# A change to a kernel

A Trainium2 kernel in Tile. Each change is traced through the code before it is run; then its result is given, and at the end why.

## The inputs

From the reference program:

~~~python
D_MODEL = 1024
BATCH = 1
SEQ = 1024
DEPTH = 1
FOX_HEADS = 8
FOX_HEAD_DIM = 64
FOX_WIDTH = FOX_HEADS * FOX_HEAD_DIM
Q_BLOCK = 128
FORGET_BIAS_INIT = 5.0
GMLP_GROUPS = 8
GMLP_GROUP_DIM = 64
GMLP_WIDTH = GMLP_GROUPS * GMLP_GROUP_DIM
GMLP_CHUNK = 128
N_EXPERTS = 32
TOP_K = 4
D_FF = D_MODEL
SWIGLU_LIMIT = 7.0
SWIGLU_ALPHA = 1.702
MOE_BLOCK = 128
PLE_DIM = 256
LN_EPS = 1e-5
DEEPNORM_ALPHA = (2.0 * DEPTH) ** 0.25
DEEPNORM_BETA = (8.0 * DEPTH) ** -0.25
OFF_Q = 0
OFF_K = OFF_Q + FOX_WIDTH
OFF_V = OFF_K + FOX_WIDTH
OFF_F = OFF_V + FOX_WIDTH
OFF_U = OFF_F + FOX_HEADS
OFF_GV = OFF_U + GMLP_WIDTH
OFF_GA = OFF_GV + GMLP_WIDTH
OFF_GB = OFF_GA + D_MODEL
D_IN_PROJ = OFF_GB + D_MODEL
SPLIT_POINTS = (OFF_K, OFF_V, OFF_F, OFF_U, OFF_GV, OFF_GA, OFF_GB)
kernel_name = 'hybrid_fox_gmlp_moe_block'
_first_inputs = setup_inputs
_narrow_inputs = setup_inputs
~~~

The reference program's inputs, by name, type and shape:

~~~text
x: float32 [1, 1024, 1024]
p: float32 [1, 1, 1024, 256]
w_in: float32 [1, 1024, 4616]
b_in: float32 [1, 4616]
gmlp_ln_g: float32 [1, 512]
gmlp_ln_b: float32 [1, 512]
w_spatial: float32 [1, 8, 128, 128]
b_spatial: float32 [1, 8, 128]
w_branch_a: float32 [1, 512, 1024]
w_branch_b: float32 [1, 512, 1024]
w_out: float32 [1, 1024, 1024]
b_out: float32 [1, 1024]
ln1_g: float32 [1, 1024]
ln1_b: float32 [1, 1024]
w_router: float32 [1, 1024, 32]
b_router: float32 [1, 32]
w_gate_up: float32 [1, 32, 1024, 2048]
b_gate_up: float32 [1, 32, 2048]
w_down: float32 [1, 32, 1024, 1024]
b_down: float32 [1, 32, 1024]
ln2_g: float32 [1, 1024]
ln2_b: float32 [1, 1024]
w_ple: float32 [1, 256, 1024]
w_ple_gate: float32 [1, 1024, 1024]
b_ple_gate: float32 [1, 1024]
ln3_g: float32 [1, 1024]
ln3_b: float32 [1, 1024]
~~~

## The kernel

This version passes the check below. Parts that the changes do not touch are left out, as marked.

~~~python
import math
from contextlib import ExitStack
import concourse.bass as bass
import concourse.tile as tile
from concourse import mybir
from concourse.bass import ds
from concourse._compat import with_exitstack
FT = mybir.dt.float32
F16 = mybir.dt.float16
BF = mybir.dt.bfloat16
I32 = mybir.dt.int32
U32 = mybir.dt.uint32
AF = mybir.ActivationFunctionType
OP = mybir.AluOpType
AX = mybir.AxisListType
ET = mybir.EngineType
P = 128
T = 1024
D = 1024
NB = T // P
KB = D // P
E = 32
H = 8
WS = 256.0
ALPHA = 2.0 ** 0.25
SEL = 64.0
EPS = 1e-5
OFF_V, OFF_U, OFF_GV, OFF_GA, OFF_GB = 1024, 1544, 2056, 2568, 3592
WIN = [256, 232, 208, 192, 180, 176, 168, 164, 160, 156, 150, 144, 138, 134, 130, 128,
       128, 128, 126, 124, 124, 120, 118, 114, 110, 108, 104, 102, 100, 98, 92, 88]
ORDER = [0, 16, 20, 17, 6, 15, 19, 3, 28, 25, 29, 1, 30, 22, 8, 21, 9, 27, 31, 10, 26, 7, 11, 23, 2, 24, 4, 13, 18, 14,
         5, 12]
N_T8, N_T4, N_T2 = 15, 16, 4
class Pipe:
    def __init__(self):
# ... lines 36 to 41 stand in the diff
            f(*args)
    def drain(self):
        while self.q:
            self.tick()
class K:
# ... lines 47 to 51 left out
        self.ps = pool("ps", space=bass.MemoryType.PSUM)
    def t8(self, shape, dtype, name):
        return self.arena.tile(shape, dtype, tag="t8", name=name, bufs=N_T8)
    def t4(self, shape, dtype, name):
        return self.arena.tile(shape, dtype, tag="t4", name=name, bufs=N_T4)
    def t2(self, shape, dtype, name):
        return self.arena.tile(shape, dtype, tag="t2", name=name, bufs=N_T2)
    def small(self, shape, dtype, name, bufs=2):
        return self.const.tile(shape, dtype, tag=name, name=name, bufs=bufs)
    def bank(self, shape=None):
        return self.ps.tile(shape or [P, 512], FT, tag="bank", name="bank", bufs=8)
    def row(self, t, src):
        self.nc.gpsimd.dma_start(t, bass.AP(tensor=src.tensor, offset=src.offset, ap=[[0, P], [1, t.shape[-1]]]))
    def split(self, hi, lo, src, scale):
        nc = self.nc
        nc.scalar.activation(hi, src, AF.Copy, scale=scale)
        nc.vector.scalar_tensor_tensor(lo, src, scale, hi, op0=OP.mult, op1=OP.subtract)
    def stage(self, parts, cols=256, st=None):
        st = st or (self.t4 if cols <= 128 else self.t8)([P, KB, cols], FT, "stage")
        for sl, src in parts:
            self.nc.sync.dma_start(st[(slice(None), *sl) if isinstance(sl, tuple) else (slice(None), sl)], src)
        return st
    def unit(self, st, cols=256, u=None):
# ... lines 75 to 95 stand in the diff
    def norm(self, x, n, g, b, eps=EPS):
        nc = self.nc
        mean, (y, c) = self.moments(x, n, eps)
        r = self.small([P, 1], FT, "nr", 4)
        nc.vector.tensor_scalar(r, y, c, None, op0=OP.mult)
        nc.vector.scalar_tensor_tensor(x, x, mean, g, op0=OP.subtract, op1=OP.mult)
        nc.vector.scalar_tensor_tensor(x, x, r, b, op0=OP.mult, op1=OP.add)
    def dump(self, name, ap):
        if self.dbg and name in self.dbg:
            self.nc.sync.dma_start(self.dbg[name], ap)
def consts(k):
# ... lines 107 to 121 left out
    k.sel = c.tile([P, P], F16, name="sel")
# ... lines 123 to 129 left out
def w_in_unit(k, c0, cols=256):
    w = k.a["w_in"]
    return k.stage([(slice(0, KB), w[0, :, c0:c0 + cols].rearrange("(k p) c -> p k c", p=P))], cols)
def three(nc, ps, n, lhs, rhs):
    for b in range(n):
        (lh, ll), (rh, rl) = lhs(b), rhs(b)
# ... lines 136 to 141 stand in the diff
    tc, nc, a = k.tc, k.nc, k.a
    b_in = a["b_in"][0]
    x = a["x"][0]
    xT = [[k.t8([P, 4, T], F16, "xT") for _ in range(2)] for _ in range(2)]
    xt = lambda sl: lambda b: tuple(xT[s][b // 4][:, b % 4, sl] for s in range(2))
# ... lines 147 to 150 left out
    def put_x(i):
        for h in range(2):
            pt = k.bank()
# ... lines 154 to 161 left out
    st = [w_in_unit(k, OFF_V, 260)]
# ... lines 163 to 168 left out
    rows = k.t2([32, P], FT, "rows")
# ... lines 170 to 174 left out
    units = {}
# ... lines 176 to 196 left out
        def fin():
            k.split(vh[:, i], vl[:, i], vf[:, :512], 1.0)
            nc.vector.tensor_scalar(f[:, i], vf[:, 512:520], 1.0 / WS, None, op0=OP.mult)
        p.at(1, fin)
    st = []
# ... lines 202 to 233 left out
    QS = 8.0 * WS * WS
    w8 = k.t2([P, 4, NB, H], FT, "w8")
    w8 = [w8[:, j] for j in range(4)]
    cd = tc.dram_tile([H, T], FT, name="c_dram")
# ... lines 238 to 249 left out
    def c2():
# ... lines 251 to 262 left out
        cN = k.t4([H, T], FT, "cN")
        nc.vector.tensor_scalar(cN, cT, -QS, None, op0=OP.mult)
        nc.sync.dma_start(cd, cN)
    p.at(2, c1)
    p.at(5, c2)
# ... lines 268 to 281 stand in the diff
                hs = slice(64 * h, 64 * h + 64)
                for r in range(2):
                    rs = slice(64 * r, 64 * r + 64)
                    if which == 0:
                        nc.sync.dma_start(s[0][rs, h, sl], tmp[hs, r])
# ... lines 287 to 294 stand in the diff
        for g in range(8):
            nc.vector.tensor_tensor(wsp[:, g], wsp[:, g], k.trilm, op=OP.mult)
        def t():
            for h in range(2):
                pt = k.bank()
                for j in range(4):
                    nc.tensor.transpose(pt[:, j * P:(j + 1) * P], wsp[:, 4 * h + j], k.identf)
# ... lines 302 to 310 stand in the diff
                st.append(qk_stage(1))
        else:
            spatial_weights()
    ug, vg, sg = {}, {}, {}
    def g_half(i, which):
# ... lines 316 to 318 left out
        ps = k.bank()
        for s in range(2):
            three(nc, ps[:, 256 * s:256 * s + 256], KB, xt(tok(i)), pair(units[("g0", "g1", "u0", "u1")[2 * which + s]]))
        dst, b = (vg[i], bg) if which == 0 else (ug[i], bu)
        def fin():
            nc.vector.scalar_tensor_tensor(dst, ps, 1.0 / WS, b, op0=OP.mult, op1=OP.add)
            nc.scalar.activation(dst, dst, AF.Gelu_apprx_tanh)
# ... lines 326 to 334 left out
        ps = k.bank()
# ... lines 336 to 339 left out
        def fin():
            nc.vector.scalar_tensor_tensor(
                s.rearrange("p (g d) -> p g d", g=8), ps.rearrange("p (g d) -> p g d", g=8),
                1.0 / (4.0 * WS), bsp[:, :, None].to_broadcast([P, 8, 64]), op0=OP.mult, op1=OP.add)
            nc.vector.tensor_tensor(s, s, ug[i], op=OP.mult)
        p.at(1, fin)
        p.at(3, g_out, i, s)
    def g_out(i, s):
        pt = k.bank()
        for j in range(4):
            nc.tensor.transpose(pt[:, j * P:(j + 1) * P], s[:, j * P:(j + 1) * P], k.identf)
        pt = pt.rearrange("p (j t) -> p j t", j=4)
        p.at(1, lambda: k.split(sT[0][:, :, tok(i)], sT[1][:, :, tok(i)], pt, 1.0))
    for i in range(NB):
        for which in range(2):
            p.tick()
            g_half(i, which)
        if i == 1:
            units["qk", 1] = k.unit(st.pop(0))
            st.append(qk_stage(2))
    aT = [k.t8([P, 4, T], F16, "aT") for _ in range(2)]
# ... lines 361 to 369 stand in the diff
        s = stacks[c]
        for b in range(0, n, 512):
            w = min(512, n - b)
            ps = k.bank()
            diag = b + w == n
            qs = s[0][:, hh, i * P:(i + 1) * P]
            nc.tensor.matmul(ps[:, :w], qs, s[1][:, hh, b:b + w], start=True, stop=False)
            if diag:
# ... lines 378 to 390 stand in the diff
            nb = min(4, i + 1 - b0)
# ... lines 392 to 399 stand in the diff
        if c not in att:
            att[c] = k.t4([P, NB, P], FT, "att")
        ps = k.bank()[:, :64]
        sl = slice(h * 64, (h + 1) * 64)
        three(nc, ps, i + 1, pair(pT), lambda b: (vh[:, b, sl], vl[:, b, sl]))
# ... lines 405 to 408 left out
    def a_out(c, q):
        for h in range(2):
            pt = k.bank()
            for j in range(4):
                nc.tensor.transpose(pt[:, j * P:(j + 1) * P], att[c][:, 4 * h + j], k.identf)
# ... lines 414 to 422 stand in the diff
            items += [(2 * c, NB - 1 - j), (2 * c + 1, j)]
        last.add(items[-1])
    q = Pipe()
    tga, early = {}, []
    fill = []
    for n, it in enumerate(items):
# ... lines 429 to 434 left out
        if r == 2 and c < 2:
# ... lines 436 to 438 left out
            else:
                st.append(w_in_unit(k, OFF_GA))
        if r == 2 and c == 2:
            tg = k.t8([P, 2, T], FT, "tga")
            gu = k.unit(st.pop(0))
# ... lines 444 to 455 stand in the diff
        c0 = P * j
        out = []
        if j >= 2:
            out.append(w_in_unit(k, OFF_GA + c0, P))
        out.append(w_in_unit(k, OFF_GB + c0, P))
        out.append(k.stage([(slice(4 * n, 4 * n + 4), w[:, c0:c0 + P].rearrange("(k p) c -> p k c", p=P))
                            for n, w in enumerate((wa, wb))], P))
        return out
    def merge(j, half, tgs, pss):
        for n in range(2):
            nc.vector.scalar_tensor_tensor(tgs[n], tgs[n], 1.0, pss[n], op0=OP.add, op1=OP.mult)
# ... lines 467 to 509 stand in the diff
    k.ple = k.tc.dram_tile([T, D], FT, name="ple_dram")
    box = {}
    def load():
        st = k.t8([P, KB, 256], FT, "stage")
        nc.sync.dma_start(st.rearrange("p (k a) c -> p k (a c)", k=2), a["w_ple"][0].rearrange("(k p) c -> p k c", p=P))
        box["st"] = st
        st = k.t8([P, KB, 256], FT, "stage")
        nc.sync.dma_start(st, a["p"][0, 0].rearrange("(i p) c -> p i c", p=P))
        box["p"] = st
    def prep():
        box["u"] = k.unit(box.pop("st")).rearrange("p s (k a) c -> p s k (a c)", k=2)
        box["pT"] = k.t8([P, 2, 2, T], F16, "pT")
    def turn(i):
        pt = k.bank()
        for j in range(4):
            nc.tensor.transpose(pt[:, j * P:(j + 1) * P], box["p"][:, i + j // 2, (j % 2) * P:(j % 2 + 1) * P], k.identf)
        pt = pt.rearrange("p (i k t) -> p k i t", i=2, k=2)
        sl = slice(i * P, (i + 2) * P)
        hi, lo = (box["pT"][:, s, :, sl].rearrange("p k (i t) -> p k i t", i=2) for s in range(2))
        def fin():
# ... lines 530 to 544 stand in the diff
    nc = k.nc
    t = k.t2([P, D], F16, name)
    r = k.t4([1, D], FT, "brow")
    s = 1024.0 / SEL
    nc.gpsimd.dma_start(r, src)
    nc.gpsimd.memset(t, 0.0)
    nc.scalar.activation(t[0:1], r, AF.Copy, scale=s)
    nc.vector.scalar_tensor_tensor(t[32:33], r, s, t[0:1], op0=OP.mult, op1=OP.subtract)
    return t
def w_out_stage(k, n):
    return k.stage([(slice(0, KB), k.a["w_out"][0][:, 256 * n:256 * n + 256].rearrange("(k p) c -> p k c", p=P))])
def mid(k, mT, uo, windows, p):
# ... lines 557 to 560 left out
    bout = row_halves(k, a["b_out"], "bout")
# ... lines 562 to 572 left out
    nc.scalar.activation(bds, bd, AF.Copy, scale=16.0)
# ... lines 574 to 583 left out
    ones = c.tile([P, P], F16, name="ones")
    nc.vector.memset(ones, 1.0)
    tris = c.tile([P, P], F16, name="tris")
# ... lines 587 to 589 left out
    for q, (r, _) in enumerate(windows):
# ... lines 591 to 604 left out
    def load(i):
        h1[i] = k.t4([P, D], FT, "h1")
        nc.sync.dma_start(h1[i], a["x"][0, i * P:(i + 1) * P, :])
# ... lines 608 to 621 stand in the diff
            if n2:
# ... lines 623 to 629 stand in the diff
            pt = k.bank()
            for j in range(4):
                b = 4 * h + j
                nc.tensor.transpose(pt[:, j * P:(j + 1) * P], h1[i][:, b * P:(b + 1) * P], k.identf)
            o, s = t[:, 4 * h:4 * h + 4], pt.rearrange("p (j t) -> p j t", j=4)
            if h:
                nc.vector.tensor_copy(o, s)
            else:
                nc.scalar.activation(o, s, AF.Copy)
        p.at(1, logits, i, t)
    def logits(i, t):
        ps = k.bank()
        for b in range(KB):
# ... lines 643 to 649 stand in the diff
        nc.vector.max(top, lo)
        nc.vector.max_index(idx, top, lo)
        g4, idf, w = k.small([P, 4], FT, "g4"), k.small([P, 4], FT, "idf"), k.small([P, 2], FT, "gw")
# ... lines 653 to 663 left out
    def gates(i):
        pg = k.bank()
        nc.tensor.transpose(pg[:E, :P], G[:, i], k.identf)
        sl = slice(i * P, (i + 1) * P)
        def fin():
            nc.scalar.activation(gst[0:32, sl], pg[:E, :P], AF.Copy, scale=GS)
            nc.scalar.activation(gst[64:96, sl], pg[:E, :P], AF.Copy, scale=GS)
            nc.vector.scalar_tensor_tensor(gst[32:64, sl], pg[:E, :P], GS, gst[0:32, sl], op0=OP.mult, op1=OP.subtract)
        p.at(1, fin)
        p.at(2, fill.append, lambda: start(i))
# ... lines 674 to 681 left out
    bgu = [k.t4([E, D], FT, "bgu") for _ in range(2)]
    for h in range(2):
        nc.gpsimd.dma_start(bgu[h], a["b_gate_up"][0, :, h * D:(h + 1) * D])
    fill = []
# ... lines 686 to 688 left out
    for i in range(NB):
        for n2 in range(2):
            p.tick()
            mix(i, n2)
            if i + 2 < NB and n2:
                load(i + 2)
            if (i, n2) == (0, 1):
                pl_load()
            if (i, n2) == (2, 1):
# ... lines 698 to 711 stand in the diff
    step()
    pcn = k.bank()
    for b in range(NB):
        nc.tensor.matmul(pcn[:E, :E], ones[:, :E], gm[:, b], start=b == 0, stop=b == NB - 1)
    for b in range(NB):
        nc.tensor.matmul(pcn[:E, E:E + 1], gm[:, b], ones[:, 0:1], start=b == 0, stop=b == NB - 1)
    key, kcol, cnt = c.tile([E, E], FT, name="key"), c.tile([E, 2], FT, name="kcol"), c.tile([E, 2], FT, name="cnt")
    nc.vector.scalar_tensor_tensor(key, pcn[:E, :E], 32.0, iota[:E], op0=OP.mult, op1=OP.subtract)
# ... lines 720 to 727 stand in the diff
    nc.vector.tensor_copy(perm2[E:], perm)
    step()
    po = k.bank()
    nc.tensor.matmul(po[:1, :E], iotap[:E], perm, start=True, stop=True)
# ... lines 732 to 741 left out
        nc.tensor.matmul(prv[:, b], gst[0:64, b * P:(b + 1) * P], perm2, start=True, stop=True)
    k.place = c.tile([P, NB, E], FT, name="place")
# ... lines 744 to 753 stand in the diff
    for b in range(NB):
        for b2 in range(b):
            nc.tensor.matmul(ppv[:, b], ones, mr[:, b2], start=b2 == 0, stop=False)
        nc.tensor.matmul(ppv[:, b], tris, mr[:, b], start=b == 0, stop=True)
# ... lines 758 to 770 stand in the diff
    tc, nc, c = k.tc, k.nc, k.const
    wrow = c.tile([1, E], FT, name="wrow")
    for r, w in enumerate(windows):
# ... lines 774 to 789 stand in the diff
    nc.vector.tensor_scalar(num2, k.iota1[:E, :NB], ps[:E, 4:5], None, op0=OP.add)
    nc.vector.tensor_tensor(num2, num2, act, op=OP.mult)
    oh = k.t4([E, NB, N_OVER], F16, "ohv")
    nc.vector.tensor_tensor(oh, k.iota1[:E, None, :N_OVER].to_broadcast([E, NB, N_OVER]),
                            num2[:, :, None].to_broadcast([E, NB, N_OVER]), op=OP.is_equal)
    vals = c.tile([E, NB, 4], F16, name="ovals")
    nc.vector.memset(vals, 0.0)
# ... lines 797 to 805 stand in the diff
    k.over_f = tc.dram_tile([N_OVER, 4], FT, name="over_f_dram")
    k.over_i = tc.dram_tile([N_OVER, 4], I32, name="over_i_dram")
# ... lines 808 to 810 left out
def moe(k, windows, rest):
# ... lines 812 to 815 left out
    R = len(windows)
    windows = {q: w for q, (_, w) in enumerate(windows)}
# ... lines 818 to 820 left out
    def expert(r):
        if r not in reg:
# ... lines 823 to 828 stand in the diff
    seq = []
    for r in range(R + 1):
        if r < R:
            for u in range(4):
# ... lines 833 to 850 stand in the diff
        return [(w0, min(P, windows[r] - w0)) for w0 in range(0, windows[r], P)]
    idx, gate, xg, xgT, hT, ys = {}, {}, {}, {}, {}, {}
    def onehot(r, place):
        W = windows[r]
# ... lines 855 to 893 left out
        pt = k.bank()
# ... lines 895 to 897 left out
        src = pt.rearrange("p (j t) -> p j t", j=4)[:, :, :n]
        hi, lo = (t[:, s, 4 * h:4 * h + 4, w0:w0 + n] for s in range(2))
        def fin():
            nc.scalar.activation(hi, src, AF.Copy, scale=16.0)
            nc.vector.scalar_tensor_tensor(lo, src, 16.0, hi, op0=OP.mult, op1=OP.subtract)
        p.at(1, fin)
    def s1(kind, r, u, p):
        W = windows[r]
        un, x = units.pop((kind, r, u)), xgT[r]
        ps = k.bank([P, 2, 256])
# ... lines 908 to 915 left out
    zs = {}
    def take(kind, r, u, ps, p):
        W = windows[r]
# ... lines 919 to 922 left out
        for c in range(2):
            nc.scalar.activation(z[:, k0 + c], ps[:, c, :W], AF.Identity,
                                 bias=bias_of(r, 2 * u + c + 4 * k0), scale=1.0 / (16.0 * WS))
        g, up = z[:, 0:2], z[:, 2:4]
        if kind == "g":
# ... lines 928 to 934 stand in the diff
        def glu1():
            nc.scalar.activation(s, g, AF.Sigmoid, scale=1.702)
            nc.vector.tensor_scalar(up, up, 7.0, -7.0, op0=OP.min, op1=OP.max)
            nc.vector.scalar_tensor_tensor(up, up, 1.0, g, op0=OP.add, op1=OP.mult)
# ... lines 939 to 948 left out
        sl = slice(half * 512, half * 512 + 512)
# ... lines 950 to 959 left out
    def s2(r, u, p):
        W = windows[r]
# ... lines 962 to 976 left out
        ps = k.bank([P, 2, 256])
        for c in range(2):
            o = ps[:, c, :W]
            for b in range(KB):
                wh, wl = (un[:, s, b, c * P:(c + 1) * P] for s in range(2))
# ... lines 982 to 985 left out
        def back():
            for w0, n in win(r):
                if u % 2 == 0:
                    yps[r, w0] = k.bank()
                pt = yps[r, w0]
                for c in range(2):
                    o = (2 * (u % 2) + c) * P
                    nc.tensor.transpose(pt[:n, o:o + P], yt[:, c, w0:w0 + n], k.identf)
                if u % 2:
# ... lines 995 to 1020 stand in the diff
                find(r + 3, pipe)
        else:
            s1(kind, r, u, pipe)
            if r == 0 and (kind, u) == ("g", 0):
                find(2, pipe)
            if u >= 2 and r + 1 < R:
                i = 2 * (u - 2) + (kind == "u")
                ws = win(r + 1)
# ... lines 1029 to 1035 stand in the diff
        ti, tf = k.small([1, 4], I32, "over_i", 1), k.small([P, 4], FT, "over_f", 1)
        nc.sync.dma_start(ti, k.over_i[ds(it, 1), :])
        nc.sync.dma_start(tf, k.over_f[ds(it, 1), :].to_broadcast([P, 4]))
        e = nc.values_load(ti[0:1, 0:1], engines=[ET.SP], min_val=0, max_val=E - 1)
        sel = k.small([P, E], FT, "over_s", 1)
# ... lines 1041 to 1049 left out
        for h in range(2, 4):
            half = k.small([P, NB], FT, "over_h", 1)
# ... lines 1052 to 1054 left out
        choose(k.obias, k.bias, 16)
        p = Pipe()
        oh = onehot(OVER, lambda b: place[:, b:b + 1])
        gather(OVER, pick(OVER, oh, lambda b: val[:, b]))
# ... lines 1059 to 1064 stand in the diff
            units[kind, OVER, u] = k.unit(weights(kind, e, u, st[m % 2]), 256, un[m % 2])
            if kind == "d":
                p.drain()
                s2(OVER, u, p)
            else:
                s1(kind, OVER, u, p)
                p.tick()
        p.drain()
# ... lines 1073 to 1095 stand in the diff
        pt = k.bank()
        for j in range(4):
            b = 4 * h + j
            nc.tensor.transpose(pt[:, j * P:(j + 1) * P], h2[i][:, b * P:(b + 1) * P], k.identf)
        pt = pt.rearrange("p (j t) -> p j t", j=4)
        k.split(hs[i][:, 0, 4 * h:4 * h + 4], hs[i][:, 1, 4 * h:4 * h + 4], pt, 4.0)
    def gate(i, n2):
        if n2 == 0:
            zs[i] = k.t4([P, D], FT, "zg")
# ... lines 1105 to 1145 stand in the diff
    k = K(ctx, tc, a, out, dbg)
    windows = [(r, (windows or WIN)[r]) for r in ORDER]
    p = Pipe()
    mT, uo = pre(k, p)
    if phases > 1:
        rest = mid(k, mT, uo, windows, p)
    if phases > 2:
        us = moe(k, windows, rest)
# ... lines 1154 to 1163 left out
    arrays, args = {}, {}
# ... lines 1165 to 1167 left out
        args[name] = nc.dram_tensor(f"in_{name}_dram", arr.shape, mybir.dt.from_np(arr.dtype), kind="ExternalInput").ap()
# ... lines 1169 to 1173 left out
~~~

## The check

Each version is built for the chip and then run in the instruction-level simulator with its race detector on. The run must end, and the outputs must be finite and agree with the reference within bounds. A version can fail by a data race, a semaphore race, a deadlock, NaN or inf, wrong values, a read of memory that it has not written, or a refusal by the build. The simulator fills memory that was never written with NaN and refuses most reads of bytes that still belong to an earlier tile. Tile gives a tile its slot at its first write; tiles of one tag take their slots in the order in which the code first writes them, while other ready work may be reordered; a deadlock over slots is found when the kernel is built. The race detector takes semaphore waits and drains, with what follows from them, as order. Queue order serves between TensorE's matmuls and transposes, except in the row-tile case below; on another engine it does not order a compute instruction's write after an earlier compute instruction's read, whatever the distance. It also counts as data races, when nothing orders them, two engines on one PSUM bank and 32-partition quadrant, reads included; two matmuls from different row tiles of one tiling mode into one bank and quadrant; and two Pool instructions in which different Q7 cores both read or both write the same 16 partitions, the cores being counted from each operand's start partition. A wait on an engine's compute instruction covers its earlier compute instructions. Most reads of SBUF or PSUM bytes last written under another tensor's name are refused, padding included.

## Change 1, to the kernel above

~~~diff
--- before.py
+++ after.py
@@ -36,6 +36,8 @@
         self.n, self.q = 0, {}
     def at(self, delay, f, *args):
         self.q.setdefault(self.n + delay, []).append((f, args))
+    def first(self, delay, f, *args):
+        self.q.setdefault(self.n + delay, []).insert(0, (f, args))
     def tick(self):
         self.n += 1
         for f, args in self.q.pop(self.n, []):
@@ -75,21 +77,23 @@
         u = u or (self.t4 if cols <= 128 else self.t8)([P, 2, KB, cols], F16, "unit")
         self.split(u[:, 0], u[:, 1], st, WS)
         return u
-    def rsqrt(self, v):
-        nc = self.nc
-        b, t, y = (self.small([P, 1], d, n, 4) for d, n in ((I32, "rs_b"), (FT, "rs_t"), (FT, "rs_y")))
-        nc.vector.tensor_scalar(b, v.bitcast(I32), 1, None, op0=OP.logical_shift_right)
-        nc.vector.tensor_scalar(y.bitcast(I32), b, -1.0, 1597463007.0, op0=OP.mult, op1=OP.add)
+    def rsqrt(self, v, eng=None):
+        eng = eng or self.nc.vector
+        b, t, y = (self.small([P, 1], d, n, 2) for d, n in ((I32, "rs_b"), (FT, "rs_t"), (FT, "rs_y")))
+        self.nc.vector.tensor_scalar(b, v.bitcast(I32), 1, None, op0=OP.logical_shift_right)
+        self.nc.vector.tensor_scalar(y.bitcast(I32), b, -1.0, 1597463007.0, op0=OP.mult, op1=OP.add)
         for c in (3.0, 12.0, 768.0):
-            nc.vector.tensor_scalar(t, y, y, v, op0=OP.mult, op1=OP.mult)
-            nc.vector.scalar_tensor_tensor(y, t, c, y, op0=OP.subtract, op1=OP.mult)
+            eng.tensor_scalar(t, y, y, v, op0=OP.mult, op1=OP.mult)
+            eng.scalar_tensor_tensor(y, t, c, y, op0=OP.subtract, op1=OP.mult)
         return y, -1.0 / 8192.0
-    def moments(self, x, n, eps=EPS):
+    def moments(self, x, n, eps=EPS, s=None):
         nc = self.nc
         k = n // 512
-        s, m, v = (self.small(sh, FT, nm) for sh, nm in (([P, 2, 6], "bn_s"), ([P, 2], "bn_m"), ([P, 1], "bn_v")))
-        for i in range(k):
-            nc.vector.bn_stats(s[:, i], x[:, i * 512:(i + 1) * 512])
+        m, v = (self.small(sh, FT, nm) for sh, nm in (([P, 2], "bn_m"), ([P, 1], "bn_v")))
+        if not s:
+            s = self.small([P, 2, 6], FT, "bn_s")
+            for i in range(k):
+                nc.vector.bn_stats(s[:, i], x[:, i * 512:(i + 1) * 512])
         nc.vector.bn_aggr(m, s[:, :k])
         nc.vector.tensor_scalar(v, m[:, 1:2], eps, None, op0=OP.add)
         return m[:, 0:1], self.rsqrt(v)
@@ -136,6 +140,19 @@
         nc.tensor.matmul(ps, lh, rh, start=b == 0, stop=False)
         nc.tensor.matmul(ps, lh, rl, start=False, stop=False)
         nc.tensor.matmul(ps, ll, rh, start=False, stop=b == n - 1)
+def pieces(nc, bank, n, lhs, rhs, fin):
+    box = []
+    def part(b0):
+        if not b0:
+            box.append(bank())
+        for b in range(b0, b0 + 2):
+            (lh, ll), (rh, rl) = lhs(b), rhs(b)
+            nc.tensor.matmul(box[0], lh, rh, start=b == 0, stop=False)
+            nc.tensor.matmul(box[0], lh, rl, start=False, stop=False)
+            nc.tensor.matmul(box[0], ll, rh, start=False, stop=b == n - 1)
+        if b0 + 2 == n:
+            fin(box[0])
+    return [lambda b0=b0: part(b0) for b0 in range(0, n, 2)]
 def pair(t, *sl):
     return lambda b: tuple(t[(slice(None), s, b, *sl)] for s in range(2))
 def pre(k, p):
@@ -268,14 +285,12 @@
     stacks = {}
     def qk_group(c, which, half):
         sl = slice(half * 512, half * 512 + 512)
-        ps = k.bank()
-        three(nc, ps, KB, pair(units["qk", c], slice(which * P, which * P + P)), xt(sl))
         bias = bqk[:, 4 * which + c:4 * which + c + 1]
-        tmp = k.t2([P, 2, 512], F16, "qk_tmp")
-        if half == 0 and which == 0:
-            stacks[c] = [k.t4([P, 2, T], F16, "stack") for _ in range(3)]
-        s = stacks[c]
-        def fin():
+        def fin(ps):
+            tmp = k.t2([P, 2, 512], F16, "qk_tmp")
+            if half == 0 and which == 0:
+                stacks[c] = [k.t4([P, 2, T], F16, "stack") for _ in range(3)]
+            s = stacks[c]
             nc.scalar.activation(tmp[:, 0], ps, AF.Identity, bias=bias)
             nc.vector.scalar_tensor_tensor(tmp[:, 1], ps, bias, tmp[:, 0], op0=OP.add, op1=OP.subtract)
             for h in range(2):
@@ -287,8 +302,9 @@
                     else:
                         for v in range(2):
                             nc.sync.dma_start(s[1 + v][rs, h, sl], tmp[hs, v])
-        p.at(1, fin)
-    qk_groups = lambda c: [lambda w=w, hf=hf: qk_group(c, w, hf) for w in range(2) for hf in range(2)]
+        return pieces(nc, k.bank, KB, pair(units["qk", c], slice(which * P, which * P + P)), xt(sl),
+                      lambda ps: p.at(1, fin, ps))
+    qk_groups = lambda c: [g for w in range(2) for hf in range(2) for g in qk_group(c, w, hf)]
     sT = [k.t8([P, 4, T], F16, "sT") for _ in range(2)]
     wspT = k.t4([P, 2, 8, P], F16, "wspT")
     def spatial_weights():
@@ -302,9 +318,10 @@
                 pt = pt.rearrange("p (j t) -> p j t", j=4)
                 k.split(wspT[:, 0, 4 * h:4 * h + 4], wspT[:, 1, 4 * h:4 * h + 4], pt, WS)
         p.at(1, t)
-    for n, g in enumerate(qk_groups(0)):
+    for n in range(4):
         p.tick()
-        g()
+        for g in qk_group(0, *divmod(n, 2)):
+            g()
         if n < 3:
             units[("g1", "u0", "u1")[n]] = k.unit(st.pop(0))
             if n == 1:
@@ -361,9 +378,10 @@
     crow, att = {}, {}
     def a_qk(h, i, q):
         c, hh = divmod(h, 2)
-        if h not in crow:
-            crow[h] = k.t4([P, T], FT, "crow")
-            nc.sync.dma_start(crow[h], cd[h:h + 1, :].to_broadcast([P, T]))
+        if c not in crow:
+            crow[c] = k.t8([P, 2, T], FT, "crow")
+            for j in range(2):
+                nc.sync.dma_start(crow[c][:, j], cd[2 * c + j:2 * c + j + 1, :].to_broadcast([P, T]))
         n = (i + 1) * P
         lg = k.t4([P, T], FT, "lg")
         mx, sm = k.small([P, 2], FT, "mx", 4), k.small([P, 2], FT, "sm", 8)
@@ -378,13 +396,13 @@
                 nc.tensor.matmul(ps[:, w - P:w], k.identb, k.causal, start=False, stop=False)
             nc.tensor.matmul(ps[:, :w], qs, s[2][:, hh, b:b + w], start=False, stop=True)
             nc.vector.tensor_tensor_reduce(
-                out=lg[:, b:b + w], in0=ps[:, :w], in1=crow[h][:, b:b + w], scale=-1.0 / QS,
+                out=lg[:, b:b + w], in0=ps[:, :w], in1=crow[c][:, hh, b:b + w], scale=-1.0 / QS,
                 scalar=mx[:, 0:1] if b else 3e38, op0=OP.add, op1=OP.min,
                 accum_out=mx[:, 1:2] if b else mx[:, 0:1])
         m = mx[:, 1:2] if n > 512 else mx[:, 0:1]
-        nc.scalar.activation(lg[:, :n], lg[:, :n], AF.Exp, bias=m, scale=-1.0, accum_out=sm[:, 0:1])
-        q.at(1, lambda: nc.vector.reciprocal(sm[:, 1:2], sm[:, 0:1]))
-        q.at(2, a_tr, h, i, lg, sm[:, 1:2], q)
+        q.at(1, lambda: nc.scalar.activation(lg[:, :n], lg[:, :n], AF.Exp, bias=m, scale=-1.0, accum_out=sm[:, 0:1]))
+        q.at(2, lambda: nc.vector.reciprocal(sm[:, 1:2], sm[:, 0:1]))
+        q.at(3, a_tr, h, i, lg, sm[:, 1:2], q)
     def a_tr(h, i, lg, rinv, q):
         pT = k.t4([P, 2, NB, P], F16, "pT")
         for b0 in range(0, i + 1, 4):
@@ -392,8 +410,10 @@
             pt = k.bank()
             for j in range(nb):
                 nc.tensor.transpose(pt[:, j * P:(j + 1) * P], lg[:, (b0 + j) * P:(b0 + j + 1) * P], k.identf)
-            pt = pt.rearrange("p (j t) -> p j t", j=4)
-            k.split(pT[:, 0, b0:b0 + nb], pT[:, 1, b0:b0 + nb], pt[:, :nb], WS)
+            pt = pt.rearrange("p (j t) -> p j t", j=4)[:, :nb]
+            hi, lo = (pT[:, s, b0:b0 + nb] for s in range(2))
+            nc.scalar.activation(hi, pt, AF.Copy, scale=WS)
+            q.at(1, nc.vector.scalar_tensor_tensor, lo, pt, WS, hi, OP.mult, OP.subtract)
         q.at(2, a_pv, h, i, pT, rinv, q)
     def a_pv(h, i, pT, rinv, q):
         c, hh = divmod(h, 2)
@@ -414,9 +434,10 @@
             sl = slice(h * 512, (h + 1) * 512)
             q.at(1, k.split, aT[0][:, c, sl], aT[1][:, c, sl], pt.rearrange("p (j t) -> p j t", j=4), 16.0)
     def gate_group(u, o, j, g, half, dst):
-        ps = k.bank()
-        three(nc, ps, KB, pair(u, slice(o, o + P)), xt(slice(half * 512, half * 512 + 512)))
-        p.at(1, lambda: nc.scalar.activation(dst, ps, AF.Tanh, bias=bgate[:, 8 * g + j:8 * g + j + 1], scale=0.5 / WS))
+        def fin(ps):
+            nc.scalar.activation(dst, ps, AF.Tanh, bias=bgate[:, 8 * g + j:8 * g + j + 1], scale=0.5 / WS)
+        return pieces(nc, k.bank, KB, pair(u, slice(o, o + P)), xt(slice(half * 512, half * 512 + 512)),
+                      lambda ps: p.at(1, fin, ps))
     items, last = [], set()
     for c in range(4):
         for j in range(NB):
@@ -444,12 +465,13 @@
             for j in range(2):
                 for half in range(2):
                     tga[j, half] = tg[:, j, half * 512:half * 512 + 512]
-                    early.append(lambda j=j, half=half: gate_group(gu, j * P, j, 0, half, tga[j, half]))
+                    early += gate_group(gu, j * P, j, 0, half, tga[j, half])
         q.tick()
         p.tick()
         a_qk(*it, q)
-        if r % 4 == 1 and fill:
-            fill.pop(0)()
+        for _ in range(2 if r < 3 else 1):
+            if fill:
+                fill.pop(0)()
     mT = [[k.t8([P, 4, T], F16, "mT") for _ in range(2)] for _ in range(2)]
     wa, wb = a["w_branch_a"][0], a["w_branch_b"][0]
     def branch_stage(j):
@@ -467,43 +489,58 @@
         nc.vector.scalar_tensor_tensor(tgs[0], tgs[0], 1.0 / 16, tgs[1], op0=OP.mult, op1=OP.add)
         sl = slice(half * 512, half * 512 + 512)
         k.split(mT[0][j // 4][:, j % 4, sl], mT[1][j // 4][:, j % 4, sl], tgs[0], 4.0 / 512)
+    wo = {0: w_out_stage(k, 0)}
     uo = []
-    wo = [w_out_stage(k, 0)]
+    def w_out(n):
+        uo.append(k.unit(wo.pop(n)))
+        if n < 3:
+            wo[n + 1] = w_out_stage(k, n + 1)
     sts = {0: branch_stage(0)}
     us = {0: [k.unit(s, P) for s in sts.pop(0)]}
     sts[1] = branch_stage(1)
-    for n in range(6):
-        q.tick()
-    for j in range(KB):
-        for half in range(2):
-            sl = slice(half * 512, half * 512 + 512)
-            u = us[j]
-            tgs = [tga[j, half] if j < 2 else k.t2([P, 512], FT, "tg"), k.t2([P, 512], FT, "tg")]
+    tgs = {}
+    def gates(j, half):
+        if j < 2:
+            tgs[j, half] = [tga[j, half], k.t4([P, 512], FT, "tg")]
+        else:
+            t = k.t4([P, 2, 512], FT, "tg")
+            tgs[j, half] = [t[:, 0], t[:, 1]]
+            for g in gate_group(us[j][-3], 0, j, 0, half, tgs[j, half][0]):
+                g()
             p.tick()
             q.tick()
-            if j >= 2:
-                gate_group(u[-3], 0, j, 0, half, tgs[0])
-                p.tick()
-                q.tick()
-            gate_group(u[-2], 0, j, 1, half, tgs[1])
+        for g in gate_group(us[j][-2], 0, j, 1, half, tgs[j, half][1]):
+            g()
+    def branches(j, half):
+        sl = slice(half * 512, half * 512 + 512)
+        pss = []
+        for src, b0 in ((aT, 0), (sT, 4)):
+            pss.append(k.bank())
+            three(nc, pss[-1], 4, lambda b: pair(us[j][-1])(b0 + b), lambda b: (src[0][:, b, sl], src[1][:, b, sl]))
+        p.at(1, merge, j, half, tgs.pop((j, half)), pss)
+    for j in range(KB + 1):
+        for half in range(2):
             p.tick()
             q.tick()
-            if half == 0 and j + 1 < KB:
-                us[j + 1] = [k.unit(s, P) for s in sts.pop(j + 1)]
-                if j + 2 < KB:
-                    sts[j + 2] = branch_stage(j + 2)
-            pss = []
-            for src, b0 in ((aT, 0), (sT, 4)):
-                pss.append(k.bank())
-                three(nc, pss[-1], 4, lambda b: pair(u[-1])(b0 + b), lambda b: (src[0][:, b, sl], src[1][:, b, sl]))
-            p.at(1, merge, j, half, tgs, pss)
-        del us[j]
-        if j == 2:
-            uo.append(k.unit(wo.pop()))
-            wo.append(w_out_stage(k, 1))
-    uo.append(k.unit(wo.pop()))
-    wo = [w_out_stage(k, n) for n in (2, 3)]
-    uo += [k.unit(s) for s in wo]
+            if j < KB:
+                gates(j, half)
+            if half == 0:
+                if j + 1 < KB:
+                    us[j + 1] = [k.unit(s, P) for s in sts.pop(j + 1)]
+                    if j + 2 < KB:
+                        sts[j + 2] = branch_stage(j + 2)
+                elif j == KB:
+                    w_out(3)
+            elif j in (4, 5, 7):
+                w_out(len(uo))
+            p.tick()
+            q.tick()
+            if j == 1:
+                q.drain()
+            if j:
+                branches(j - 1, half)
+        us.pop(j - 1, None)
+    p.tick()
     return mT, uo
 def ple_proj(k, p):
     nc, a = k.nc, k.a
@@ -530,15 +567,19 @@
             for kk in range(2):
                 k.split(hi[:, kk], lo[:, kk], pt[:, kk], 16.0)
         p.at(1, fin)
-    def tile_(i):
+    def tile_(i, h):
         u = box["u"]
-        o = k.t4([P, D], FT, "ple")
-        for h in range(2):
-            ps = k.bank()
-            three(nc, ps, 2, pair(box["pT"], slice(i * P, (i + 1) * P)), pair(u, slice(h * 512, h * 512 + 512)))
+        if h == 0:
+            box[i] = k.t4([P, D], FT, "ple")
+        o = box[i]
+        ps = k.bank()
+        three(nc, ps, 2, pair(box["pT"], slice(i * P, (i + 1) * P)), pair(u, slice(h * 512, h * 512 + 512)))
+        def fin():
             nc.scalar.activation(o[:, h * 512:(h + 1) * 512], ps, AF.Copy, scale=1.0 / (16.0 * WS))
-        nc.gpsimd.dma_start(k.ple[i * P:(i + 1) * P, :], o)
-    return load, prep, [lambda i=i: turn(i) for i in range(0, NB, 2)], [lambda i=i: tile_(i) for i in range(NB)]
+            if h:
+                nc.gpsimd.dma_start(k.ple[i * P:(i + 1) * P, :], box.pop(i))
+        p.at(1, fin)
+    return load, prep, [lambda i=i: turn(i) for i in range(0, NB, 2)], [lambda i=i, h=h: tile_(i, h) for i in range(NB) for h in range(2)]
 GS = 2.0 ** 14
 AS = 16.0 * GS
 def row_halves(k, src, name):
@@ -608,14 +649,14 @@
     def mix(i, n2):
         ps = k.bank()
         sl = slice(n2 * 512, n2 * 512 + 512)
-        nc.tensor.matmul(ps, k.sel, bout[:, sl], start=True, stop=False)
         for n in range(2):
             o = ps[:, n * 256:(n + 1) * 256]
             for b in range(KB):
                 (mh, ml), (wh, wl) = (mT[s][b // 4][:, b % 4, i * P:(i + 1) * P] for s in range(2)), pair(uo[2 * n2 + n])(b)
-                nc.tensor.matmul(o, mh, wh, start=False, stop=False)
+                nc.tensor.matmul(o, mh, wh, start=b == 0, stop=False)
                 nc.tensor.matmul(o, mh, wl, start=False, stop=False)
-                nc.tensor.matmul(o, ml, wh, start=False, stop=n == 1 and b == KB - 1)
+                nc.tensor.matmul(o, ml, wh, start=False, stop=False)
+            nc.tensor.matmul(o, k.sel, bout[:, n2 * 512 + n * 256:n2 * 512 + n * 256 + 256], start=False, stop=True)
         x = h1[i][:, sl]
         def fin():
             nc.vector.scalar_tensor_tensor(x, x, ALPHA * 4.0 * WS, ps, op0=OP.mult, op1=OP.add)
@@ -623,7 +664,7 @@
                 k.norm(h1[i], D, g1, b1, EPS * (4.0 * WS) ** 2)
                 nc.sync.dma_start(k.h1d[i * P:(i + 1) * P, :], h1[i])
                 p.at(2, turn, i)
-        p.at(1, fin)
+        (p.at if i + 1 < NB else p.first)(1, fin)
     def turn(i):
         t = k.t4([P, KB, P], FT, "h1T")
         for h in range(2):
@@ -643,7 +684,7 @@
             nc.tensor.matmul(ps[:, :E], t[:, b], wr[:, b], start=b == 0, stop=b == KB - 1)
         p.at(1, choose, i, ps)
     def choose(i, ps):
-        lo = k.small([P, E], FT, "lo")
+        lo = k.small([P, E], FT, "lo", 1)
         nc.vector.tensor_tensor(lo, ps[:, :E], br, op=OP.add)
         k.dump(f"lo{i}", lo)
         top, idx = k.small([P, 8], FT, "top"), k.small([P, 8], U32, "idx")
@@ -698,14 +739,15 @@
                 pl_prep()
                 fill += pl_turns
                 fill += pl_tiles
-            if n2 == 0 and fill and i < 7:
+            if fill and i < 7:
                 fill.pop(0)()
     def step(n=1):
+        p.tick()
         for _ in range(n):
-            p.tick()
             if fill:
                 fill.pop(0)()
-    step(5)
+    for n in (3, 2, 1, 1, 1):
+        step(n)
     k.dump("G", G)
     gm = k.small([P, NB, E], F16, "gm", 1)
     nc.vector.tensor_scalar(gm, G, 0.0, None, op0=OP.is_gt)
@@ -720,8 +762,8 @@
     nc.vector.scalar_tensor_tensor(kcol[:, 0:1], pcn[:E, E:E + 1], 32.0, iotap[:E], op0=OP.mult, op1=OP.subtract)
     nc.vector.tensor_copy(cnt[:, 0:1], pcn[:E, E:E + 1])
     nc.vector.tensor_copy(cnt[:, 1:2], iotap[:E])
-    gt, rank = c.tile([E, E], FT, name="gt"), c.tile([E, 1], FT, name="rank")
-    nc.vector.tensor_scalar(gt, key, kcol[:, 0:1], None, op0=OP.is_gt, op1=OP.add, accum_out=rank)
+    rank = c.tile([E, 1], FT, name="rank")
+    nc.vector.tensor_scalar(key, key, kcol[:, 0:1], None, op0=OP.is_gt, op1=OP.add, accum_out=rank)
     perm, perm2 = c.tile([E, E], FT, name="perm"), c.tile([64, E], F16, name="perm2")
     nc.vector.tensor_scalar(perm, qrank, rank, None, op0=OP.is_equal)
     nc.vector.tensor_copy(perm2[:E], perm)
@@ -744,10 +786,6 @@
     mr = k.small([P, NB, E], F16, "gm", 1)
     nc.vector.tensor_scalar(mr, prv, 0.0, None, op0=OP.is_gt)
     k.split(k.val[:, :, 2], k.val[:, :, 3], prv, 1.0)
-    pb = k.bank()
-    for n in range(16):
-        nc.tensor.matmul(pb[:, n * E:(n + 1) * E], bgu[n // 8][:, (n % 8) * P:(n % 8 + 1) * P], perm,
-                         start=True, stop=True)
     step()
     pp = k.bank()
     ppv = pp[:, :NB * E].rearrange("p (b e) -> p b e", b=NB)
@@ -758,13 +796,16 @@
     nc.vector.scalar_tensor_tensor(k.place, ppv, 1.0, mr, op0=OP.add, op1=OP.mult)
     k.dump("place", k.place)
     k.bias = c.tile([P, 16, E], FT, name="bias")
-    nc.scalar.activation(k.bias, pb.rearrange("p (n e) -> p n e", n=16), AF.Copy)
-    k.dump("bias", k.bias)
     def rest():
-        while fill:
+        pb = k.bank()
+        for n in range(16):
+            nc.tensor.matmul(pb[:, n * E:(n + 1) * E], bgu[n // 8][:, (n % 8) * P:(n % 8 + 1) * P], perm,
+                             start=True, stop=True)
+        nc.scalar.activation(k.bias, pb.rearrange("p (n e) -> p n e", n=16), AF.Copy)
+        k.dump("bias", k.bias)
+        for _ in range(3):
             step()
-        p.drain()
-        overflow(k, [w for _, w in windows], ones, tris)
+        return step, p, overflow(k, [w for _, w in windows], ones, tris)
     return rest
 N_OVER = 64
 def overflow(k, windows, ones, tris):
@@ -774,16 +815,20 @@
         nc.gpsimd.memset(wrow[:, r:r + 1], float(w))
     one = c.tile([1, 1], FT, name="one")
     nc.vector.memset(one, 1.0)
+    yield
     ps = k.bank()
     nc.tensor.matmul(ps[:E, 0:1], wrow, one, start=True, stop=True)
+    yield
     first = c.tile([E, NB], FT, name="first")
     nc.gpsimd.iota(first, pattern=[[P, NB]], base=0, channel_multiplier=0, allow_small_or_imprecise_dtypes=True)
     nc.vector.tensor_scalar(first, first, ps[:E, 0:1], None, op0=OP.add)
     act, num, n16 = c.tile([E, NB], FT, name="act"), c.tile([E, 1], FT, name="num"), c.tile([E, 1], F16, name="n16")
     nc.vector.tensor_scalar(act, first, k.rcnt[:, 0:1], None, op0=OP.is_lt, op1=OP.add, accum_out=num)
     nc.vector.tensor_copy(n16, num)
+    yield
     nc.tensor.matmul(ps[:E, 4:5], tris[:E, :E], n16, start=True, stop=True)
     nc.tensor.matmul(ps[:1, 8:9], n16, ones[:E, 0:1], start=True, stop=True)
+    yield
     k.n_over = c.tile([1, 1], I32, name="n_over")
     nc.vector.tensor_copy(k.n_over, ps[:1, 8:9])
     num2 = c.tile([E, NB], FT, name="num2")
@@ -797,9 +842,11 @@
     nc.vector.tensor_copy(vals[:, :, 0], k.rcnt[:, 1:2].to_broadcast([E, NB]))
     nc.vector.tensor_copy(vals[:, :, 1], k.iotap[:E].to_broadcast([E, NB]))
     nc.vector.tensor_copy(vals[:, :, 2], first)
+    yield
     po = k.bank()
     for j in range(NB):
         nc.tensor.matmul(po[:N_OVER, :4], oh[:, j], vals[:, j], start=j == 0, stop=j == NB - 1)
+    yield
     tf, ti = c.tile([N_OVER, 4], FT, name="otf"), c.tile([N_OVER, 4], I32, name="oti")
     nc.vector.tensor_copy(tf, po[:N_OVER, :4])
     nc.vector.tensor_copy(ti, po[:N_OVER, :4])
@@ -823,6 +870,8 @@
             reg[r] = nc.values_load(k.order[0:1, r:r + 1], engines=[ET.SP], min_val=0, max_val=E - 1)
         return reg[r]
     def weights(kind, e, u, st=None):
+        if kind == "w":
+            return k.stage([(slice(0, KB), a["w_ple_gate"][0][:, 256 * u:256 * u + 256].rearrange("(k p) c -> p k c", p=P))])
         c0 = 256 * u + (D if kind == "u" else 0)
         w = (wdn if kind == "d" else wgu)[ds(e, 1), :, c0:c0 + 256]
         return k.stage([(slice(0, KB), w.rearrange("o (k p) c -> p (o k) c", p=P))], 256, st)
@@ -833,18 +882,23 @@
                 seq += [("g", r, u), ("u", r, u)]
         if r:
             seq += [("d", r - 1, u) for u in range(4)]
+    loads = seq + [("w", R, u) for u in range(4)]
     staged, units = {}, {}
-    def stage(n):
-        if n < len(seq):
-            kind, r, u = seq[n]
-            staged[n] = weights(kind, expert(r), u)
+    def stage(n, wait=False):
+        if n < len(loads):
+            kind, r, u = loads[n]
+            st = None
+            if wait:
+                st = k.t8([P, KB, 256], FT, "stage")
+                nc.gpsimd.memset(st[0:1, 0, 0:1], 0.0)
+            staged[n] = weights(kind, expert(r) if r < R else None, u, st)
     def high(n):
-        if n < len(seq):
-            units[seq[n]] = k.t8([P, 2, KB, 256], F16, "unit")
-            nc.scalar.activation(units[seq[n]][:, 0], staged[n], AF.Copy, scale=WS)
+        if n < len(loads):
+            units[loads[n]] = k.t8([P, 2, KB, 256], F16, "unit")
+            nc.scalar.activation(units[loads[n]][:, 0], staged[n], AF.Copy, scale=WS)
     def low(n):
-        if 0 <= n < len(seq):
-            u = units[seq[n]]
+        if 0 <= n < len(loads):
+            u = units[loads[n]]
             nc.vector.scalar_tensor_tensor(u[:, 1], staged.pop(n), WS, u[:, 0], op0=OP.mult, op1=OP.subtract)
             stage(n + N_AHEAD)
     def win(r):
@@ -928,7 +982,7 @@
             p.at(1, lambda: nc.vector.tensor_scalar(g, g, 7.0, None, op0=OP.min))
             return
         del zs[r, u]
-        s = k.t2([P, 2, 256], FT, "sig")[:, :, :W]
+        s = (k.osig if r == OVER else k.t2([P, 2, 256], FT, "sig"))[:, :, :W]
         if u == 0:
             hT[r] = k.t8([P, 2, KB, 256], F16, "hT")
         hi, lo = (hT[r][:, i, 2 * u:2 * u + 2, :W] for i in range(2))
@@ -995,26 +1049,40 @@
                     p.at(1, put, r, w0, n, u // 2, pt)
         p.at(1, lambda: nc.scalar.activation(yt[:, :, :W], ps[:, :, :W], AF.Copy))
         p.at(3, back)
-    for n in range(N_AHEAD):
+    for n in range(2):
         stage(n)
     find(0, pipe)
     for _ in range(4):
         pipe.tick()
+    for n in range(2, N_AHEAD):
+        stage(n, True)
     find(1, pipe)
+    for n in range(2):
+        high(n)
+        low(n)
+    step, p, over = rest()
     for _ in range(4):
         pipe.tick()
-    rest()
-    for n in range(LEAD):
-        high(n)
-        low(n - 1)
     for h in range(2):
         for w0, n in win(0):
             turn(0, w0, n, h, pipe)
             pipe.tick()
+    for n in range(2, LEAD):
+        high(n)
+        low(n)
     for n, (kind, r, u) in enumerate(seq):
         pipe.tick()
         high(n + LEAD)
-        low(n + LEAD - 1)
+        if n:
+            low(n + LEAD - 1)
+        if n < 12:
+            step()
+        if n == 12:
+            p.drain()
+        if n >= 30:
+            next(over, None)
+        if n == len(seq) - 3:
+            post_rows(k)
         if kind == "d":
             s2(r, u, pipe)
             if u == 0:
@@ -1029,7 +1097,8 @@
                 if i % 2 < len(ws):
                     turn(r + 1, *ws[i % 2], i // 2, pipe)
     pipe.drain()
-    us = [post_unit(k, n) for n in range(4)]
+    low(len(seq) + LEAD - 1)
+    us = [units.pop(("w", R, u)) for u in range(4)]
     windows[OVER] = P
     n = nc.values_load(k.n_over[0:1, 0:1], min_val=0, max_val=N_OVER)
     with tc.For_i(0, n, 1) as it:
@@ -1059,6 +1128,7 @@
         for h in range(2):
             turn(OVER, 0, P, h, p)
             p.tick()
+        k.osig = k.t2([P, 2, 256], FT, "sig")
         st = [k.t8([P, KB, 256], FT, "stage") for _ in range(2)]
         un = [k.t8([P, 2, KB, 256], F16, "unit") for _ in range(2)]
         for m, (kind, u) in enumerate([(x, u) for u in range(4) for x in "gu"] + [("d", u) for u in range(4)]):
@@ -1073,23 +1143,40 @@
     return us
 LEAD, N_AHEAD = 4, 6
 OVER = "over"
-def post_unit(k, n):
-    w = k.a["w_ple_gate"][0]
-    return k.unit(k.stage([(slice(0, KB), w[:, 256 * n:256 * n + 256].rearrange("(k p) c -> p k c", p=P))]))
+def post_rows(k):
+    k.bg = row_halves(k, k.a["b_ple_gate"], "bg")
+    k.rows = {}
+    for n in ("ln2_g", "ln2_b", "ln3_g", "ln3_b"):
+        k.rows[n] = k.t4([P, D], FT, n)
+        k.row(k.rows[n], k.a[n][0])
 def post(k, us, p):
-    nc, a = k.nc, k.a
-    bg = row_halves(k, a["b_ple_gate"], "bg")
-    rows = {}
-    for n in ("ln2_g", "ln2_b", "ln3_g", "ln3_b"):
-        rows[n] = k.t4([P, D], FT, n)
-        k.row(rows[n], a[n][0])
+    nc, rows = k.nc, k.rows
     h2, hs, pl, zs = {}, {}, {}, {}
+    col = lambda name: k.small([P, 1], FT, name, 2)
     def load(i):
-        h2[i], pl[i] = k.t4([P, D], FT, "h2"), k.t4([P, D], FT, "pl")
+        h2[i] = k.t4([P, D], FT, "h2")
         nc.sync.dma_start(h2[i], k.acc[i * P:(i + 1) * P, :])
+    def load_p(i):
+        pl[i] = k.t4([P, D], FT, "pl")
         nc.sync.dma_start(pl[i], k.ple[i * P:(i + 1) * P, :])
-    def first(i):
-        k.norm(h2[i], D, rows["ln2_g"], rows["ln2_b"], EPS * AS * AS)
+    def stats(x, scale, n):
+        s, m, q, v = (col(f"{c}_{n}") for c in "smqv")
+        w = k.t2([P, D], F16, "junk")
+        nc.scalar.activation(w, x, AF.Copy, scale=1.0 / scale, accum_out=s)
+        yield
+        nc.vector.tensor_scalar(m, s, -scale / D, None, op0=OP.mult)
+        nc.scalar.activation(w, x, AF.Square, bias=m, accum_out=q)
+        yield
+        nc.vector.tensor_scalar(v, q, 1.0 / D, EPS * scale * scale, op0=OP.mult, op1=OP.add)
+        y, c = k.rsqrt(v, nc.gpsimd)
+        yield
+        apply(x, n, m, (y, c))
+    def apply(x, n, m, r):
+        y, c = r
+        nc.vector.scalar_tensor_tensor(x, x, m, rows[n + "_g"], op0=OP.add, op1=OP.mult)
+        t = k.small([P, 1], FT, "nr", 4)
+        nc.vector.tensor_scalar(t, y, c, None, op0=OP.mult)
+        nc.vector.scalar_tensor_tensor(x, x, t, rows[n + "_b"], op0=OP.mult, op1=OP.add)
     def turn(i, h):
         if h == 0:
             hs[i] = k.t4([P, 2, KB, P], F16, "h2T")
@@ -1105,41 +1192,68 @@
         z, t = zs[i], hs[i]
         ps = k.bank()
         sl = slice(n2 * 512, n2 * 512 + 512)
-        nc.tensor.matmul(ps, k.sel, bg[:, sl], start=True, stop=False)
         for n in range(2):
             o = ps[:, n * 256:(n + 1) * 256]
             for b in range(KB):
                 (hh, hl), (wh, wl) = (t[:, s, b] for s in range(2)), pair(us[2 * n2 + n])(b)
-                nc.tensor.matmul(o, hh, wh, start=False, stop=False)
+                nc.tensor.matmul(o, hh, wh, start=b == 0, stop=False)
                 nc.tensor.matmul(o, hh, wl, start=False, stop=False)
-                nc.tensor.matmul(o, hl, wh, start=False, stop=n == 1 and b == KB - 1)
+                nc.tensor.matmul(o, hl, wh, start=False, stop=False)
+            nc.tensor.matmul(o, k.sel, k.bg[:, n2 * 512 + n * 256:n2 * 512 + n * 256 + 256], start=False, stop=True)
         def fin():
             nc.scalar.activation(z[:, sl], ps, AF.Sigmoid, scale=1.0 / (4.0 * WS))
             nc.vector.tensor_tensor(z[:, sl], z[:, sl], pl[i][:, sl], op=OP.mult)
             nc.vector.scalar_tensor_tensor(z[:, sl], h2[i][:, sl], ALPHA, z[:, sl], op0=OP.mult, op1=OP.add)
+            if i == NB - 1:
+                nc.vector.bn_stats(end[:, n2], z[:, sl])
         p.at(1, fin)
-    def last(i):
-        k.norm(zs[i], D, rows["ln3_g"], rows["ln3_b"])
-        nc.sync.dma_start(k.out[0, i * P:(i + 1) * P, :], zs.pop(i))
-    for i in range(3):
-        load(i)
-    first(0)
+    def store(i):
+        nc.gpsimd.dma_start(k.out[0, i * P:(i + 1) * P, :], zs.pop(i))
+    end = k.small([P, 2, 6], FT, "end", 1)
+    load(0)
+    load(1)
+    load_p(0)
+    load(2)
+    for i in range(2):
+        k.norm(h2[i], D, rows["ln2_g"], rows["ln2_b"], EPS * AS * AS)
+        if i == 0:
+            for h in range(2):
+                turn(i, h)
+    run = []
+    def go(n=2):
+        for s in run[:n]:
+            next(s, None)
+    for i in range(NB):
+        go(1)
+        p.tick()
+        go()
+        if i > 1:
+            store(i - 2)
+        gate(i, 0)
+        if i + 1 < NB:
+            for h in range(2):
+                turn(i + 1, h)
+            load_p(i + 1)
+        run = ([stats(h2[i + 2], AS, "ln2")] if i + 2 < NB else []) + ([stats(zs[i - 1], 1.0, "ln3")] if i else [])
+        go()
+        go()
+        go()
+        p.tick()
+        gate(i, 1)
+        if i + 3 < NB:
+            load(i + 3)
+    go()
+    store(NB - 2)
+    p.tick()
+    z = zs.pop(NB - 1)
+    mean, (y, c) = k.moments(z, D, EPS, end)
+    r = k.small([P, 1], FT, "nr", 4)
+    nc.vector.tensor_scalar(r, y, c, None, op0=OP.mult)
     for h in range(2):
-        turn(0, h)
-    for i in range(NB):
-        for n2 in range(2):
-            p.tick()
-            gate(i, n2)
-            if i + 1 < NB:
-                if n2 == 0:
-                    first(i + 1)
-                    if i + 3 < NB:
-                        load(i + 3)
-                else:
-                    for h in range(2):
-                        turn(i + 1, h)
-        p.at(2, last, i)
-    p.drain()
+        sl = slice(512 * h, 512 * h + 512)
+        nc.vector.scalar_tensor_tensor(z[:, sl], z[:, sl], mean, rows["ln3_g"][:, sl], op0=OP.subtract, op1=OP.mult)
+        nc.vector.scalar_tensor_tensor(z[:, sl], z[:, sl], r, rows["ln3_b"][:, sl], op0=OP.mult, op1=OP.add)
+        nc.sync.dma_start(k.out[0, (NB - 1) * P:, sl], z[:, sl])
 @with_exitstack
 def block_kernel(ctx: ExitStack, tc: tile.TileContext, a: dict, out: bass.AP, dbg=None, phases=9, windows=None):
     ctx.enter_context(tc.manual_schedule())
~~~

### Trace

1. The diff in order.
   - `Pipe.first`: queue insert at the front.
   - `rsqrt`: takes an engine; `rs_*` tags go from 4 to 2 slots. `moments` accepts ready statistics.
   - `pieces`: eight K-blocks as four closures on one bank.
   - `qk_group`, `gate_group`: use `pieces`; `tmp` and `stack` are now made in `fin`.
   - `crow`: one t8 tile [P,2,T] per head pair instead of t4 per head.
   - `a_qk`, `a_tr`: Exp and the low half delayed by a tick.
   - Branch loop: gates of j run one j ahead of branches; `tg` moves from t2 to t4; `wo` staged one at a time.
   - `tile_`: split into halves, evacuation one tick later.
   - `mix`, `gate`: bias matmul moved to the end of each 256-column group, start flag at b == 0.
   - `lo` 1 slot, `gt` removed, `pb` moved into `rest`, `overflow` a generator.
   - `moe`: `loads` adds four "w" units, `stage(n, True)` memsets four bytes first, `osig` is made outside the loop of 12 products.
   - `post`: new `stats` on ScalarE with the t2 tag "junk" in F16, rsqrt on GpSimd, `apply`, new store order.

2. `pieces`: does the accumulation stay one group? `part(0)` allocates, then b = 0,1; `part(2)` b = 2,3; `part(6)` b = 6,7 and `fin`. start at b = 0, stop at b = 7, one tile in `box`. Other matmuls between pieces use other banks, since two live tiles never share one. Closed. In `qk_group` the first `fin` in queue order is which 0, half 0, and it makes `stacks[c]`; later ones find it.

3. `mix`: two groups now share a bank, each with start. n = 0 finishes all of b = 0..7 and its bias with stop before n = 1 issues start at b = 0. The Trainium skill says first_mm clears bits, not data, over the bank and quadrants; group 0 issues no later matmul, so its sums stand. The final fin reads after both. `gate` has the same form. Closed.

4. t8 slots around the branch loop (15). xT 4, sT 2, aT 2, mT 4 make 12. At j = 4 `w_out(0)` holds its stage and unit, at most 14; the next stage follows the split that releases the first. At j = 5 two units and a stage, 15. At j = 7, half 1, a third unit would be the sixteenth, but `gates(7, 1)`, the last reader of xT, is written before `w_out(len(uo))`, so four slots come free. No circular wait there.

5. t4 in the same loop (16). At half 0 of j: the last unit of j-1 is 1, units of j are 3, units of j+1 are 3, stages of j+2 are 3, `tg` about 3: 13. `att` and `lg` are drained by `q.drain()` at j = 1. Closes.

6. `crow`: does the second pair's tile wait on a later reader? All reads are in `a_qk` itself, before the next pair's first DMA. Columns `[:, hh, b:b + w]` match the DMA of row 2c + j. Closes.

7. `stage(n, True)`: memset by GpSimd of `st[0:1, 0, 0:1]`, then the DMA overwrites the whole tile under the same name; Tile orders the write after write. "w" loads: n = 384..387 after 384 products; `high(n + LEAD)` at n = 383 reaches 387, and `low(len(seq) + LEAD - 1)` writes the last low half before `units.pop`. Complete.

8. `overflow` as generator: advanced from n = 30, six yields, seven segments, done at n = 36. `k.n_over` is made before `values_load`. Closes.

9. `post` order, by hand. i = 0: h2[0], h2[1] normalised, `turn(0)` done. `run` = [stats(h2[2])], three `go()` emit Copy, Square, rsqrt. i = 1: `go(1)` emits `apply` for h2[2]; `turn(2)` follows. `run` = [h2[3], zs[0]]. i = 2: `go(1)` applies h2[3], `go()` applies zs[0], `store(0)`. i = 7: `run` = [zs[6]]; the `go()` after the loop applies it, `store(6)` follows. Two `rs_y` tiles are live at most, two slots. Order is sound.

10. Sign of the mean: m = -scale/D times the sum of x/scale, that is -mean; `apply` uses `op0=OP.add`. Right. v = q/D + EPS·scale², in x's units. Right.

11. GpSimd operands: v, t, y are SBUF [P, 1], fp32, all starting at partition 0; no PSUM. The shift and integer step stay on `self.nc.vector`. Each core rereads only its own partitions. Closes.

12. Question: do the values written to `w` fit its dtype? `w = k.t2([P, D], F16, "junk")`. First pass: `scale=1.0 / scale` brings x to order 1, inside F16's 65504. Second pass: `nc.scalar.activation(w, x, AF.Square, bias=m, accum_out=q)` has no scale. For "ln2", scale is AS = 16·2^14 = 2^18 = 262144, and x is h2 read from `k.acc` in those units, as EPS·AS·AS confirms.

13. With x - mean of order 2^18, the square is about 2^36 = 6.9e10. The F16 limit is exceeded once |x - mean| passes 256, about 0.001 in true units. So nearly every element of `w` leaves fp32 as finite and rounds to inf in F16. This starts with stats(h2[2]) at i = 0, on any schedule. For "ln3", scale 1.0, squares are far smaller and fit.

14. Does anything save it? `q` is fp32, and the Trainium skill states that the accumulator adds fp32 results, so q is about 7e13 and v stays finite; `w` is never read. The final output could thus be right, but an inf stands in a written tile on the way.

15. Weighing: the slots, banks and orders examined close; omitted lines leave the const total unformed, with growth near a hundred bytes. The overflow of the F16 junk tile is certain on every schedule. The forecast is that infinities turn up in the Square output of the LayerNorm statistics, unless an unread inf is tolerated.

Verdict before the run: it produces NaN or inf (chance of passing: 22 in 100).

### Result

The version was refused by the build.

~~~text
ValueError: I-33225: Engine Pool is invalid for TensorScalarPtr instruction. Must be DVE. A scalar_tensor_tensor runs only on the Vector engine (DVE), and the compiler refuses the program. Use nc.vector.scalar_tensor_tensor
  line 1240, in post: go()
  line 1225, in go: next(s, None)
  line 1171, in stats: y, c = k.rsqrt(v, nc.gpsimd)
  line 87, in rsqrt: eng.scalar_tensor_tensor(y, t, c, y, op0=OP.subtract, op1=OP.mult)
~~~

## Trying a fix

The message refuses a scalar_tensor_tensor on Pool: that instruction runs only on the Vector engine. `stats` calls `k.rsqrt(v, nc.gpsimd)` (line 1171), so `eng` is Pool, and the first pass of the constant loop reaches `eng.scalar_tensor_tensor(y, t, c, y, ...)` (line 87). The change set this off by replacing `nc.vector` with `eng` there. The build's first stats generator gets that far on its third advance, at line 1225, called by the `go()` of line 1240. The `eng.tensor_scalar` just before it was traced without refusal. A repair can form (t - c) * y from instructions that Pool has, keeping the Newton steps there as the change intended: for example a `tensor_scalar` subtract in `t`, then a `tensor_tensor` multiply into `y`. No other printed scalar_tensor_tensor is issued on Pool.

~~~diff
--- before.py
+++ after.py
@@ -85,5 +85,6 @@
         for c in (3.0, 12.0, 768.0):
             eng.tensor_scalar(t, y, y, v, op0=OP.mult, op1=OP.mult)
-            eng.scalar_tensor_tensor(y, t, c, y, op0=OP.subtract, op1=OP.mult)
+            eng.tensor_scalar(t, t, c, None, op0=OP.subtract)
+            eng.tensor_tensor(y, t, y, op=OP.mult)
         return y, -1.0 / 8192.0
     def moments(self, x, n, eps=EPS, s=None):
~~~

The two operations give the same fp32 product, need no new tile, and all operands are [P, 1] in SBUF, starting at partition 0, so each core stays on its partitions. The refusal should go. Left as risks are a later refusal of the pointer-scalar `tensor_scalar` on Pool, and the unread F16 `junk`, which takes infinities from Square at ln2 scale; the check may reject those if it looks beyond outputs. Unformed slot totals weigh a little more. Chance of passing: 60 in 100.

The patched version passed the check.

The pass confirms that `tensor_scalar` with pointer scalars and `tensor_tensor` are accepted on Pool, and that the Square write to the F16 `junk` tile does not fail the check; the patched version was not run on a chip. The patch cures the fault and adds no order as such. It gives up the fused step: each of the three steps is now one instruction longer, also where `rsqrt` stays on Vector. No other printed place needs mending.

## Why change 1 failed

The rule that decides the case is the build's: a `scalar_tensor_tensor` is an instruction of the Vector engine alone, whatever its operands. Before the change `rsqrt` had no engine argument and issued everything on `nc.vector`. The default still does so for `k.norm` and `moments`, which is why the calls traced before the one from `stats` were not refused.

On a chip. The build refuses this version, so no program exists and nothing reaches a chip.

The trace in hindsight. Step 11 went wrong. It took up the GpSimd operands and checked memory space, shape, dtype and start partition, then closed. It never asked whether the instruction itself exists on that engine. The quoted line `eng.scalar_tensor_tensor(y, t, c, y, ...)`, with `eng` equal to `nc.gpsimd`, showed a three-operand form moved to Pool. In the printed kernel every other `scalar_tensor_tensor` is taken from the Vector engine, including the one in the old `rsqrt`. That was a sign to look twice, though not a proof.

Steps 12 to 15 built the forecast on inf in the F16 `junk` tile. The arithmetic shows a range risk in a tile that no printed line reads. The patched version keeps `w = k.t2([P, D], F16, "junk")` and the `AF.Square` line, and it passed, so that write does not fail the check. Step 14 had named this way out.

Step 9 counts two live `rs_y` tiles. Nothing in the results contradicts that.

To carry over. When a change passes a different engine into a helper, check each instruction in the helper for legality on that engine, not only its operands: `scalar_tensor_tensor` is refused on Pool, while `tensor_scalar` with [P, 1] scalars and `tensor_tensor` were accepted here.
